# Two-layer trunk: gated recurrence, attention and Strassen squared-ReLU MLPs

A Trainium2 kernel in Tile, and a series of changes to it. Each change is traced through the code, then its result is given.

Weights and stored hidden blocks pass through `Stream`: the sync queue loads an item into a buffer of tag `ws`, Scalar copies it to a rounded `hi`, and Vector computes the remainder `lo`, so that `mm3` forms each product from three matmuls into PSUM. In the MLPs each quad of four items is first combined by `sums`, and `Quads` runs seven products per unit or step, with the seventh delayed into the following one. In timed mode every product calls `ws.flush()`, which emits pending `low` work from `los` until 4 cost units are spent, then counts `ws.now` up and calls `ws.pump()`, which loads, sums and splits further items. The counters `ns`, `cap` and `lag` bound how many raw buffers and split tiles are in use and how long an item waits after its load. Hidden units are stored to `hid` by the Scalar queue and read back as `a` items for the second matrix.

## The inputs

The reference program's inputs, by name, type and shape:

~~~text
x: float32 [1, 1024, 1024]
c: float32 [1, 1024]
ada_w: float32 [2, 1024, 6144]
ada_b: float32 [2, 6144]
norm1_g: float32 [2, 1024]
norm2_g: float32 [2, 1024]
mlp_w1: float32 [2, 1024, 4096]
mlp_w2: float32 [2, 4096, 1024]
lru_w_in: float32 [1, 1024, 2816]
lru_conv_w: float32 [1, 4, 1408]
lru_conv_b: float32 [1, 1408]
lru_gate_a_w: float32 [1, 16, 88, 88]
lru_gate_a_b: float32 [1, 1408]
lru_gate_x_w: float32 [1, 16, 88, 88]
lru_gate_x_b: float32 [1, 1408]
lru_lambda: float32 [1, 1408]
lru_w_out: float32 [1, 1408, 1024]
kv_norm_g: float32 [1024]
kv_ada_w: float32 [1024, 2048]
kv_ada_b: float32 [2048]
kv_w: float32 [1024, 2048]
k_norm_g: float32 [64]
attn_w_q: float32 [1, 1024, 1024]
q_norm_g: float32 [1, 64]
rel_bias: float32 [1, 16, 257]
attn_w_o: float32 [1, 1024, 1024]
~~~

## The kernel

This version passes the check below. Parts that the changes do not touch are left out, as marked.

~~~python
from contextlib import ExitStack
import concourse.bass as bass
import concourse.tile as tile
from concourse import mybir
from concourse.masks import make_identity
from concourse._compat import with_exitstack
F32 = mybir.dt.float32
F32R = mybir.dt.float32r
AF = mybir.ActivationFunctionType
ALU = mybir.AluOpType
AX = mybir.AxisListType.X
S = 1024
D = 1024
KD = 8
W = 1408
NT = 11
BLK = 88
NH = 16
HD = 64
EPS = 1e-6
HALF = 512
BIG = 1e30
def _done(t):
    return [b for b in range(W // BLK) if (b * BLK + BLK - 1) // 128 == t]
def _pieces(b):
    lo, hi = b * BLK, b * BLK + BLK
    for t in range(lo // 128, (hi - 1) // 128 + 1):
        a, z = max(lo, t * 128), min(hi, t * 128 + 128)
        yield t, slice(a - t * 128, z - t * 128), slice(a - lo, z - lo)
_VEC = {}
# ... lines 31 to 37 left out
NVEC = _off
STEPS = range(16)
PROD = [(0, 0, "B11", 0, True), (0, 1, "T1", 1, True), (1, 0, "T2", 0, False),
        (1, 1, "B22", 1, False), (2, 1, "B21", 2, True), (2, 0, "T3", 0, False),
        (3, 0, "T4", 0, False)]
HID = ["B11", "T2", "T1", "B22", "B21", "T3", "T4", "B12"]
HLOADS = [("B11", "T1"), ("T2", "B22"), ("B21", "T3"), ("T4",)]
NAMES = [x[2] for x in PROD]
class Stream:
    def __init__(self, nc, slot, wh, ws):
        self.nc, self.slot, self.wh, self.ws, self.ns = nc, slot, wh, ws, 7
        self.items = []
        self.loaded = self.raw = self.ring = self.pos = self.now = 0
        self.queue = {"p": [], "w": [], "a": [], "u": []}
        self.live = {"w": 0, "a": 0, "u": 0}
        self.cap = {"w": 8, "a": 0, "u": 3}
        self.lag = {"p": 4, "w": 0, "a": 2, "u": 4}
        self.hold = None
        self.used = -1
        self.stop = ()
        self.timed = self.early = self.strict = False
        self.stored = set()
        self.los, self.jobs = [], []
    def item(self, loads, parts, to="w", rows=128, raw=True, after=None, use=None,
             dep=None):
        it = dict(loads=loads, parts=parts, to=to, rows=rows, raw=raw, after=after, use=use, dep=dep,
                  n=len(self.items), at=0, op=[], left=1 if use else len(parts), need=[],
                  cost=sum(1 if one else 2 for _, _, one in parts))
        self.items.append(it)
        self.queue[to].append(it)
        return it
    def add(self, src, n, use=None):
        if use is None:
            return self.item([(0, n, src)], [(0, n, False)], rows=src.shape[0])
        prev = self.items[-1] if self.items else None
        return self.item([(0, n, src)], [], to="u", after=prev, use=lambda t: use(t[:, :n]))
    def add_quad(self, a11, a12, a21, a22, n, eng):
        both = (0, 2 * n, False)
        its = [self.item([(0, n, a11)], [both]), self.item([], [both]),
               self.item([(n, n, a12)], [both]),
               self.item([(0, n, a21), (n, n, a22)], [(n, n, True)])]
        def sums():
            x0, x1, x2, x3 = (it["st"] for it in its)
            a, b = slice(0, n), slice(n, 2 * n)
            for out, in0, in1, op in ((x0[:, b], x3[:, a], x3[:, b], ALU.add),
                                      (x2[:, a], x3[:, a], x0[:, a], ALU.subtract),
                                      (x1[:, a], x2[:, a], x3[:, b], ALU.add),
                                      (x1[:, b], x2[:, b], x1[:, a], ALU.subtract)):
                eng.tensor_tensor(out=out, in0=in0, in1=in1, op=op)
        pre = dict(its[3], parts=[], use=lambda t: sums(), left=1, raw=None, need=[its[3]], at=0)
        self.queue["p"].append(pre)
        for it in its:
            it["need"] = [pre]
        return its
    def interleave(self, n):
        q = self.queue["w"]
        a, b = q[-n : -n // 2], q[-n // 2 :]
        q[-n:] = [x for two in zip(a, b) for x in two]
    def load(self, most=None):
        while self.loaded < (len(self.items) if self.hold is None else self.hold):
            it = self.items[self.loaded]
            if most is not None and it["n"] >= most:
                return
            if it["dep"] is not None and it["dep"] not in self.stored:
                return
            if it["raw"]:
                if self.raw >= self.ns:
                    return
                self.raw += 1
            else:
                if self.live["u"] >= self.cap["u"]:
                    return
                self.live["u"] += 1
            it["ring"] = it["raw"] and self.ring < 7
            if it["ring"]:
                self.ring += 1
                st = self.ws.tile([128, 1024], F32, name=f"ws{it['n']}", tag="ws")
            else:
                st = self.slot()
            for o, n, src in it["loads"]:
                dst = st[: src.shape[0], o : o + n]
                if len(src.shape) == 3:
                    dst = dst.rearrange("p (a b) -> p a b", b=src.shape[2])
                self.nc.sync.dma_start(dst, src)
            it["st"], it["tick"] = st, self.now
            self.loaded += 1
    def ready(self, it, kind, most):
        if it["n"] >= self.loaded or (most is not None and it["n"] >= most):
            return False
        if any(x["left"] and x["raw"] is None for x in it["need"]):
            return False
        if self.timed:
            t = self.items[it["n"]]["tick"]
            if self.now < t + self.lag[kind]:
                return False
        elif it["after"] is not None and it["after"]["left"]:
            return False
        if it["use"]:
            return not self.timed or kind == "p" or self.used < self.now
        return self.live[it["to"]] + (1 if it["parts"][it["at"]][2] else 2) <= self.cap[it["to"]]
    def step(self, it):
        it["left"] -= 1
        if it["use"]:
            if it["raw"] is None and self.strict:
                los, self.los = self.los, []
                for low in los:
                    low[2]()
            it["use"](it["need"][0]["st"] if it["raw"] is None else it["st"])
            self.used = self.now
            self.at(0 if self.early else 2, self.release, it)
        else:
            c0, n, one = it["parts"][it["at"]]
            rows, src = it["rows"], it["st"][: it["rows"], c0 : c0 + n]
            def tile(what):
                if it["to"] == "a":
                    return self.slot(F32R)
                return self.wh.tile([128, 1024], F32R, name=f"{what}{it['n']}", tag="wh")
            early, hi = self.early, tile("wh")
            hi, lo = (hi[:, 0:n], hi[:, n : 2 * n]) if one else (hi, tile("wl"))
            self.nc.scalar.activation(out=hi[:rows, :n], in_=src, func=AF.Copy)
            it["at"] += 1
            def low():
                self.nc.vector.tensor_tensor(
                    out=lo[:rows, :n], in0=src, in1=hi[:rows, :n].bitcast(F32), op=ALU.subtract)
                it["op"].append((hi, lo))
                it["hi"], it["lo"] = it["op"][0]
                if not early and len(it["op"]) == len(it["parts"]):
                    self.at(2, self.release, it)
            self.live[it["to"]] += 1 if one else 2
            if self.timed:
                self.los.append((self.now - 1, n / HALF, low))
            else:
                low()
            if early and not it["left"]:
                self.release(it)
    def release(self, it):
        if it["raw"]:
            self.raw -= 1
            self.ring -= it["ring"]
        elif it["raw"] is False:
            self.live["u"] -= 1
    def at(self, d, f, *a):
        if self.timed and d:
            self.jobs.append((self.now + d, f, a))
        else:
            f(*a)
    def run(self):
        while True:
            due = [x for x in self.jobs if x[0] <= self.now]
            if not due:
                return
            for x in due:
                self.jobs.remove(x)
                x[1](*x[2])
    def late(self, cost, low):
        if self.timed:
            self.los.append((self.now, cost, low))
        else:
            low()
    def flush(self, most=4):
        keep = []
        for low in self.los:
            if most <= 0 or low[0] == self.now:
                keep.append(low)
                continue
            most -= low[1]
            low[2]()
        self.los = keep
    def tick(self, most=4):
        self.run()
        self.flush(most)
        self.now += 1
        self.pump()
    def drain(self):
        while self.jobs or self.los:
            jobs, self.jobs = self.jobs, []
            for _, f, a in jobs:
                f(*a)
            los, self.los = self.los, []
            for low in los:
                low[2]()
    def pump(self, most=None):
        more = True
        while more:
            more = False
            self.load(most)
            for kind, q in self.queue.items():
                if q and kind not in self.stop and self.ready(q[0], kind, most):
                    more = True
                    self.step(q[0])
                    if not q[0]["left"]:
                        q.pop(0)
    def next(self):
        while self.items[self.pos]["to"] != "w":
            self.pos += 1
        it = self.items[self.pos]
        self.pos += 1
        assert self.timed or "hi" in it, "split not emitted"
        return it
    def free(self, to, n):
        self.live[to] -= n
        self.pump()
    def done(self, it):
        self.free(it["to"], it["cost"])
@with_exitstack
def trunk(ctx: ExitStack, tc: tile.TileContext, I, out, dbg=None, stop=None):
    nc = tc.nc
    V, A_, PE, G = nc.vector, nc.scalar, nc.tensor, nc.gpsimd
    cp = ctx.enter_context(tc.tile_pool(name="cp", bufs=1))
    ap_ = ctx.enter_context(tc.tile_pool(name="ap", bufs=38))
    whp = ctx.enter_context(tc.tile_pool(name="whp", bufs=8))
    wsp = ctx.enter_context(tc.tile_pool(name="wsp", bufs=7))
    pp = tc.tile_pool(name="pp", bufs=8, space=bass.MemoryType.PSUM)
    pools = {"b": pp.__enter__()}
    dp = ctx.enter_context(tc.tile_pool(name="dp", bufs=1, space=bass.MemoryType.DRAM))
    cnt = [0]
    def slot(dt=F32, tag="a", shape=(128, 1024)):
        cnt[0] += 1
        return ap_.tile(list(shape), dt, name=f"s{cnt[0]}", tag=tag)
    def bank(shape=(128, 512)):
        cnt[0] += 1
        return pools["b"].tile(list(shape), F32, name=f"b{cnt[0]}", tag="b")
    def hs(half):
        return slice(half * HALF, (half + 1) * HALF)
    def mm3(ps, ah, al, bh, bl, start, stop, more=False):
        PE.matmul(ps, ah, bh, start=start, stop=False, skip_group_check=more)
        PE.matmul(ps, ah, bl, start=False, stop=False, skip_group_check=more)
        return PE.matmul(ps, al, bh, start=False, stop=stop, skip_group_check=more).ins
    def split(src, hi, lo):
        A_.activation(out=hi, in_=src, func=AF.Copy)
        V.tensor_tensor(out=lo, in0=src, in1=hi.bitcast(F32), op=ALU.subtract)
    vec = cp.tile([128, NVEC], F32, name="vec")
    nc.scalar.dma_start(vec, I["vecs"])
    def vc(n, i=0, w=1):
        o = _VEC[n][0] + i
        return vec[:, o : o + w]
    ident = cp.tile([128, 128], F32, name="ident")
    make_identity(nc, ident)
    ones = cp.tile([128, 128], F32, name="ones")
    G.memset(ones, 1.0)
    cb = cp.tile([128, 1024], F32, name="cb")
    mods = [cp.tile([128, 48], F32, name=f"mod{l}") for l in range(2)]
    kvmod = cp.tile([128, 16], F32, name="kvmod")
    aa = cp.tile([128, 40], F32, name="aa")
    ws = Stream(nc, slot, whp, wsp)
    def ada_use(dst, bias, after=None):
        def use(t):
            V.tensor_tensor_reduce(out=t, in0=t, in1=cb, op0=ALU.mult, op1=ALU.add, scale=1.0,
                                   scalar=bias, accum_out=dst)
            if after is not None:
                after()
        return use
    def gain(i, mod, j, g, m, w):
        V.scalar_tensor_tensor(out=aa[:, i * 8 + m : i * 8 + m + w],
                               in0=mod[:, j * 8 + m : j * 8 + m + w], scalar=1.0, in1=g,
                               op0=ALU.add, op1=ALU.mult)
# ... lines 294 to 303 left out
    def part(l, j):
        gi, g = {1: (2 * l, f"n1g{l}"), 4: (2 * l + 1, f"n2g{l}")}.get(j, (None, None))
        return ada_items(ada[l], mods[l], f"ab{l}", j, j * 8, gi, g)
    rest = part(0, 2) + part(0, 4) + part(0, 3) + part(0, 5)
    def some(n):
        for _ in range(n):
            if rest:
                ws.add(*rest.pop(0))
    def gate_item(bs):
        for b in bs:
            if b % 4 == 0:
                ws.add(I["gates"][b // 4], 8 * BLK)
    def w_in(*us):
        for u in us:
            ws.add(I["w_in"][u], 1024)
# ... lines 319 to 323 left out
    for t in range(4, NT):
        w_in(NT + t)
        some({8: 3, 9: 2, 10: 3}.get(t, 0))
        gate_item(_done(t - 1))
        w_in(t)
    gate_item(_done(NT - 1))
    ygd = dp.tile([NT, 128, S], F32, name="ygd")
    ygits = []
    def yg_items(n):
        for _ in range(n):
            k = len(ygits)
            ygits.append(ws.item([(0, S, ygd[k])], [(0, HALF, True), (HALF, HALF, True)], to="a",
                                 dep=k))
    def w_out(c, j):
        kn = 4 if c else 3
        ws.add(I["w_out"][c * 4 + j][:, : kn * 256], kn * 256)
# ... lines 340 to 354 left out
    hid = dp.tile([16, 128, 8, HALF], F32, name="hid")
    hitems = {}
    assert len(rest) == 72
    def ada_late(n):
        for _ in range(n):
            if rest:
                src, _n, use = rest.pop(0)
                ws.item([(0, 1024, src)], [], to="u", raw=False, use=use)
    def hid_item(l, what):
        (p, nm), n = what[0], len(what)
        v, p = p, p % 16
        if n == 1:
            src = hid[p][:, HID.index(nm) : HID.index(nm) + 1]
        elif what[1][0] == v:
            i, d = HID.index(nm), HID.index(what[1][1]) - HID.index(nm)
            src = hid[p][:, i : i + d + 1 : d]
        else:
            src = hid[p : p + 2, :, HID.index(nm)].rearrange("a p b -> p a b")
        it = ws.item([(0, n * HALF, src)], [(x * HALF, HALF, True) for x in range(n)], to="a")
        for x, w in enumerate(what):
            hitems[(l, *w)] = (it, x)
    def mlp_units(l):
        for f in range(4):
            ws.add(I["w1"][l][f], 1024)
        for q in range(2, 16):
            u, v = I["w1"][l][2 * q], I["w1"][l][2 * q + 1]
            ws.add_quad(u[:, :512], u[:, 512:], v[:, :512], v[:, 512:], 512, V)
            ada_late(0 if l or q in (2, 14, 15) else 2 if q == 3 else 4 if q < 9 else 3)
        ws.interleave(8)
        for s in STEPS[: 16 if l else 15]:
            def quad(s):
                c = slice(s * 128, s * 128 + 512)
                ws.add_quad(*(I["w2"][l][s % 4][x][:, c] for x in range(4)), 512,
                            G if s > 1 else V)
            if s == 0:
                for nm in NAMES:
                    hid_item(l, [(0, nm), (1, nm)])
                    hid_item(l, [(2, nm), (3, nm)])
                    if nm == "B11":
                        quad(0)
                    elif nm == "T3":
                        quad(1)
            elif s > 1:
                quad(s)
            if l or s < 14:
                if s < 15:
                    for nms in HLOADS:
                        hid_item(l, [(s + 4, nm) for nm in nms])
        if l == 0:
            for e in range(2):
                ws.add(I["w2t"][e], 1024)
            hid_item(l, [(18, "B11"), (18, "B12")])
            hid_item(l, [(18, "B22"), (18, "B21")])
            hid_item(l, [(16, "B12"), (17, "B12")])
            hid_item(l, [(15, "B12")])
    mlp_units(0)
    for g in range(2):
# ... lines 412 to 422 left out
    class Norm:
        def __init__(self, h, a, sh):
            self.h, self.a, self.sh = h, a, sh
            self.acc = None
            self.r = slot()
            self.hh, self.hl = [None] * KD, [None] * KD
        def sq(self, k, cols, lag=1):
            n = cols.stop - cols.start
            if self.acc is None:
                self.acc = slot()
            if k == 0:
                A_.activation(out=self.acc[:, cols], in_=self.h[k][:, cols], func=AF.Square)
            else:
                t = slot()
                A_.activation(out=t[:, :n], in_=self.h[k][:, cols], func=AF.Square)
                ws.at(lag, lambda: V.tensor_tensor(out=self.acc[:, cols], in0=self.acc[:, cols],
                                                   in1=t[:, :n], op=ALU.add))
        def mm(self, half, ps=None):
            ps = ps or bank()
            for j in range(4):
                o = half * HALF + j * 128
                PE.matmul(ps[:, j : j + 1], self.acc[:, o : o + 128], ones[:, 0:1], start=True,
                          stop=True)
            cnt[0] += 1
            q = cp.tile([128, 16], F32, name=f"q{cnt[0]}", tag="q", bufs=2)
# ... lines 448 to 456 left out
        def bc(self, half, ps=None):
            ps = ps or bank()
            PE.matmul(ps, ones, self.dg[:, :HALF], start=True, stop=True)
            A_.activation(out=self.r[:, hs(half)], in_=ps, func=AF.Copy)
        def mod(self, half, ks):
            modulate(self, ks, half, self.h, self.r, self.a, self.sh)
# ... lines 463 to 476 left out
    class NormS(Norm):
        def __init__(self, h, a, sh):
            super().__init__(h, a, sh)
            self.op = {}
            cnt[0] += 1
            self.dram = dp.tile([KD, 128, S], F32, name=f"hsp{cnt[0]}")
        def sq(self, k, cols, lag=1):
            nc.sync.dma_start(self.dram[k][:, cols], self.h[k][:, cols])
            super().sq(k, cols, lag)
        def mod(self, half, ks):
            ts = [self.h[k][:, hs(half)] for k in ks]
            for k, t in zip(ks, ts):
                V.scalar_tensor_tensor(out=t, in0=t, scalar=self.a[:, k : k + 1],
                                       in1=self.r[:, hs(half)], op0=ALU.mult, op1=ALU.mult)
            def parts():
                for k, t in zip(ks, ts):
                    A_.activation(out=t, in_=t, func=AF.Identity, bias=self.sh[:, k : k + 1])
                    self.part(t, f"B{1 + k // 4}{1 + half}", k % 4)
            ws.at(1, parts)
        def part(self, src, name, k):
            o = slot(F32R)
            hi, lo = o[:, :HALF], o[:, HALF:]
            A_.activation(out=hi, in_=src, func=AF.Copy)
            def low():
                V.tensor_tensor(out=lo, in0=src, in1=hi.bitcast(F32), op=ALU.subtract)
                self.op[name, k] = (hi, lo)
            ws.late(1, low)
        def sums(self, k):
            assert all((f"B{a}{b}", k) in self.op for a in (1, 2) for b in (1, 2))
            x, y = self.h[k], self.h[k + 4]
            a, b = hs(0), hs(1)
            for out, in0, in1 in ((y[:, b], x[:, b], y[:, b]), (x[:, b], x[:, b], x[:, a]),
                                  (x[:, a], x[:, a], y[:, b]), (y[:, a], y[:, a], x[:, a])):
                V.tensor_tensor(out=out, in0=in0, in1=in1, op=ALU.subtract)
            for src, nm in ((x[:, b], "T1"), (x[:, a], "T2"), (y[:, b], "T3"), (y[:, a], "T4")):
                ws.at(1, self.part, src, nm, k)
    def rsqrt(v, s, y, u):
        A_.activation(out=s, in_=v, func=AF.Sqrt)
        V.reciprocal(out=y, in_=s)
        V.tensor_tensor(out=u, in0=y, in1=y, op=ALU.mult)
        V.tensor_tensor(out=u, in0=u, in1=v, op=ALU.mult)
        V.tensor_scalar(out=u, in0=u, scalar1=-0.5, scalar2=1.5, op0=ALU.mult, op1=ALU.add)
        V.tensor_tensor(out=y, in0=y, in1=u, op=ALU.mult)
    def proj(it, half, hh, hl):
        ps = bank()
        for k in range(KD):
            c = slice(k * 128, (k + 1) * 128)
# ... lines 524 to 526 left out
    class Quads:
        def __init__(self):
            self.late = None
        def product(self, x, its, bk, n, mov, read, after):
            w, e, nm, b, new = PROD[x]
            it = its[w]
            for k in range(n):
                c = slice((e * n + k) * 128, (e * n + k) * 128 + 128)
                mh, ml = mov[nm, k]
                mm3(bk[b], it["hi"][:, c], it["lo"][:, c], mh, ml, new and k == 0, k == n - 1,
                    True)
            read(x, bk[b])
            ws.flush()
            after(x)
            if x in (1, 3, 5, 6):
                ws.live["w"] -= it["cost"]
            ws.now += 1
            ws.pump()
        def end(self):
            if self.late is not None:
                late, self.late = self.late, None
                self.product(6, *late)
        def step(self, *a):
            a = (a[0], [bank() for _ in range(3)], *a[1:])
            for x in range(6):
                self.product(x, *a)
                if x == 1:
                    self.end()
            self.late = a
        def pair(self, *two):
            two = [(a[0], [bank(), bank(), None], *a[1:]) for a in two]
            for x in (0, 2, 4):
                for n, a in enumerate(two):
                    if x == 4:
                        a[1][2] = bank()
                    self.product(x, *a)
                    self.product(x + 1, *a)
                    if x == 0 and n == 0:
                        self.end()
            self.product(6, *two[0])
            self.late = two[1]
    def tail(its, body, nrm):
        for n, it in enumerate(its):
            for m in body(n, it, 0):
                if nrm:
                    nrm.sq(m, hs(0))
        for n, it in enumerate(its):
            for m in body(n, it, 1):
                if nrm:
                    nrm.sq(m, hs(1))
            ws.done(it)
            if nrm:
                if n == 0:
                    nrm.mm(0)
                elif n == 1:
                    nrm.bc(0)
                    nrm.mod(0, (0, 1))
                elif n < len(its) - 1:
                    nrm.mod(0, (2, 3, 4))
                else:
                    nrm.mod(0, range(5 if n == 3 else 2, KD))
    def head(k, nrm, more=False):
        if more and k < 4:
            nrm.mod(0, (k + 4,))
        if k == 1:
            nrm.mm(1)
        elif k == 2:
            nrm.bc(1)
            ws.at(1, nrm.mod, 1, (0, 1))
            ws.at(2, nrm.mod, 1, (2, 3))
        elif k == 4:
            nrm.mod(1, (4, 5))
            ws.at(1, nrm.mod, 1, (6, 7))
    def dump(name, tiles):
        if dbg and name in dbg:
            for k, t in enumerate(tiles):
                nc.sync.dma_start(dbg[name][k], t if t.dtype == F32 else t.bitcast(F32))
    order = ExitStack()
# ... lines 605 to 607 left out
    def load_x(half):
        for k in range(KD):
            nc.sync.dma_start(xt[k][:, hs(half)], I["xT"][k][:, hs(half)])
    def load_ada(k):
        for j in (1, 0):
            t = slot()
            nc.sync.dma_start(t, ada[0][j * 8 + k])
            st.append(t)
# ... lines 616 to 627 left out
    sp = cp.tile([128, 8 * 16], F32, name="sp")
# ... lines 629 to 650 left out
    def ada_k(k):
        for j in (1, 0):
            ada_use(mods[0][:, j * 8 + k : j * 8 + k + 1], vc("ab0", j * 8 + k))(st.pop(0))
        gain(0, mods[0], 1, vc("n1g0", k), k, 1)
    def sq_b(*ks):
        for k in ks:
            n1.sq(k, hs(1))
    def normed(half, *ks):
        for k in ks:
            V.tensor_tensor(out=xt[k][:, hs(half)], in0=xt[k][:, hs(half)],
                            in1=n1.r[:, hs(half)], op=ALU.mult)
# ... lines 662 to 668 left out
    def lows(k, half):
        t, hi, lo = (a[k][:, hs(half)] for a in (xt, n1.hh, n1.hl))
        V.tensor_tensor(out=lo, in0=t, in1=hi.bitcast(F32), op=ALU.subtract)
# ... lines 672 to 748 left out
    def tick():
        ws.tick(2)
    xc, xb, yg, ym, xraw, R = {}, {}, {}, {}, {}, {}
    def gelu(t, pss):
        yg[t] = slot()
        for half, ps in enumerate(pss):
            A_.activation(out=yg[t][:, hs(half)], in_=ps, func=AF.Gelu_apprx_tanh)
    def xr_out(t, half, ps):
        if half == 0:
            xraw[t], xc[t] = slot(), slot()
        A_.activation(out=xc[t][:, hs(half)], in_=ps, func=AF.Identity,
                      scale=vc("cw", 3 * NT + t), bias=vc("cb", t))
        A_.activation(out=xraw[t][:, hs(half)], in_=ps, func=AF.Copy)
    def conv(t):
        xr, y = xraw.pop(t), xc[t]
        for d in (1, 2, 3):
            V.scalar_tensor_tensor(out=y[:, d:], in0=xr[:, : S - d],
                                   scalar=vc("cw", (3 - d) * NT + t), in1=y[:, d:],
                                   op0=ALU.mult, op1=ALU.add)
    def copies(t):
        for b in _done(t):
            x = slot()
            for u, ps, bs in _pieces(b):
                G.dma_start(x[bs], xc[u][ps])
            xb[b] = [x]
    def split_hi(t):
        for b in _done(t):
            hi = slot(F32R)
            A_.activation(out=hi[:BLK], in_=xb[b][0][:BLK], func=AF.Copy)
            xb[b].append(hi)
# ... lines 779 to 785 left out
    def conved(t):
        conv(t)
        at(1, copies, t)
        late = t > 2
        at(4 if late else 3, split_hi, t)
        at(5 if late else 4, split_lo, t)
# ... lines 792 to 811 left out
    def tanhs(bs):
        for b in bs:
            R[b].append(slot()[:BLK])
            A_.activation(out=R[b][2], in_=R[b][0], func=AF.Tanh, scale=n4[:BLK, b : b + 1])
# ... lines 816 to 822 left out
    def scan(b):
        r, x, tau, v = R.pop(b)
        V.scalar_tensor_tensor(out=v, in0=r, scalar=1.0, in1=v, op0=ALU.add, op1=ALU.mult)
        V.scalar_tensor_tensor(out=r, in0=r, scalar=1.0, in1=tau, op0=ALU.add, op1=ALU.mult)
        V.tensor_scalar(out=r, in0=r, scalar1=-1.0, scalar2=1.0, op0=ALU.mult, op1=ALU.add)
        at(1, scan2, b, r, x, tau, v)
    def scan2(b, r, x, tau, v):
        V.tensor_tensor(out=v, in0=v, in1=x, op=ALU.mult)
        V.tensor_tensor_scan(out=tau, data0=r, data1=v, initial=0.0, op0=ALU.mult, op1=ALU.add)
        at(1, ycopy, b, tau)
# ... lines 833 to 839 left out
    def gated(u):
        y, g = ym.pop(u), yg.pop(u)
        V.tensor_tensor(out=g, in0=g, in1=y, op=ALU.mult)
        at(1, nc.sync.dma_start, ygd[u], g)
        at(3, ws.stored.add, u)
# ... lines 845 to 864 left out
    def xr(t):
        proj2(ws.next(), lambda half, ps: xr_out(t, half, ps))
        conved(t)
    def gate(t):
        pss = []
        proj2(ws.next(), lambda half, ps: pss.append(ps))
        at(0, gelu, t, pss)
# ... lines 872 to 897 left out
    def load_h(n):
        for _ in range(n):
            h.append(slot())
            nc.sync.dma_start(h[-1], I["xT"][len(h) - 1])
# ... lines 902 to 910 left out
    def into_h(m, half, ps):
        V.scalar_tensor_tensor(out=h[m][:, hs(half)], in0=ps, scalar=g1[:, m : m + 1],
                               in1=h[m][:, hs(half)], op0=ALU.mult, op1=ALU.add)
    chunks = [(half, e) for half in range(2) for e in range(2)]
    for j in range(4):
# ... lines 916 to 919 left out
        for c, ys in enumerate((ygits[:3], ygits[3:7])):
            for ps, (half, e) in zip(pss, chunks):
                part_of(ps, its[c], e, half, ys, c == 0, c == 1)
                if c:
                    into_h(2 * j + e, half, ps)
                elif j == 0 and half == 0:
                    load_h(2)
                tick()
# ... lines 928 to 931 left out
    ws.cap["a"] = 8
    its = [ws.next() for _ in range(4)]
    def chunk(j, half, e):
        m, ps = 2 * j + e, bank()
        part_of(ps, its[j], e, half, ygits[7:], True, True)
        into_h(m, half, ps)
        at(int(m < KD - 1), n2.sq, m, hs(half), int(m < KD - 2))
# ... lines 939 to 942 left out
    for j in range(4):
        for e in range(2):
            chunk(j, 1, e)
            n = 2 * j + e
            if n == 1:
                n2.mm(0)
            elif n == 3:
                n2.bc(0)
            elif n > 3:
                n2.mod(0, (n - 4,))
            ws.tick()
# ... lines 954 to 958 left out
    if stop == "mixer":
        return
    def mlp(l, h, nrm, nxt, last=None):
        with ExitStack() as given:
            if l:
                given.enter_context(tc.manual_schedule())
            ws.timed = ws.early = True
            h = mlp_body(l, h, nrm, nxt, last)
            ws.drain()
            ws.timed = ws.early = False
        if l == 0:
            order.close()
        return h
    def mlp_body(l, h, nrm, nxt, last):
        g2 = mods[l][:, 40:48]
        def store(p, ca, cb_):
            f = "p (a b) -> p a b"
            def squares():
                if l == 0 and p in (0, 1, 2, 15):
                    nc.scalar.dma_start(hid[p][:, 0:8:7], ca.rearrange(f, a=2))
                else:
                    nc.scalar.dma_start(hid[p][:, 0:1], ca[:, hs(0)].unsqueeze(1))
                nc.scalar.dma_start(hid[p][:, 3:5], cb_.rearrange(f, a=2))
            def sums():
                a, b = hs(0), hs(1)
                for out, in0, in1 in ((cb_[:, a], ca[:, b], cb_[:, a]),
                                      (ca[:, b], ca[:, b], ca[:, a]),
                                      (ca[:, a], ca[:, a], cb_[:, a]),
                                      (cb_[:, b], cb_[:, b], ca[:, a])):
                    V.tensor_tensor(out=out, in0=in0, in1=in1, op=ALU.subtract)
            def rest_():
                nc.scalar.dma_start(hid[p][:, 1:3], ca.rearrange(f, a=2))
                nc.scalar.dma_start(hid[p][:, 5:7], cb_.rearrange(f, a=2))
            for d, job in zip({12: (2, 3, 4), 13: (2, 3, 4), 14: (2, 4, 10), 15: (6, 8, 13)}.get(p, (2, 4, 8)),
                              (squares, sums, rest_)):
                ws.at(d, job)
        def relu2(t, src=None):
            A_.activation(out=t, in_=t if src is None else src, func=AF.Relu)
            A_.activation(out=t, in_=t, func=AF.Square)
        its = [ws.next() for _ in range(4)]
        ps = [bank() for _ in its]
        hk = [(slot(), slot()) for _ in range(2)]
        place = {(0, 0): (0, 0), (0, 1): (0, 1), (1, 1): (1, 0), (1, 0): (1, 1)}
        def out(f, half, ps):
            x, y = place[f % 2, half]
            t = hk[f // 2][x][:, hs(y)]
            relu2(t, ps)
        def plain(ps, it, k, half):
            c = slice(k * 128, (k + 1) * 128)
            mh, ml = nrm.op[f"B{1 + k // 4}{1 + half}", k % 4]
            mm3(ps, it["hi"][:, c], it["lo"][:, c], mh, ml, k == 0, k == KD - 1)
        ws.ns = 6
        for k in range(KD + 1):
            for f, it in enumerate(its):
                for x in ([k] if k < KD else []) if f < 3 else [6, 7] if k == KD else range(k - 2, k - 1):
                    if x >= 0:
                        plain(ps[f], it, x, 0)
            ws.flush()
            head(k, nrm, l == 0)
            ws.stop = ("p",) if k < 5 else ()
            if k == 7:
                for f in range(3):
                    out(f, 0, ps[f])
            elif k == 8:
                out(3, 0, ps[3])
                nrm.sums(0)
            if k:
                ws.tick()
        for f, it in enumerate(its):
            ps = bank()
            for k in range(KD):
                plain(ps, it, k, 1)
                if k == 3:
                    if f < 3:
                        nrm.sums(f + 1)
                    ws.tick()
            out(f, 1, ps)
            ws.done(it)
            if f % 2:
                store(f // 2, *hk[f // 2])
            ws.tick()
        ws.ns = 7
        h = [None] * KD
        def reload(*ks):
            for k in ks:
                h[k] = slot()
                nc.sync.dma_start(h[k], nrm.dram[k])
        ws.strict = True
        quads = Quads()
        def hidden(p):
            ca, cb_ = slot(), slot()
            spots = (ca[:, hs(0)], cb_[:, hs(0)], ca[:, hs(1)], ca[:, hs(1)], ca[:, hs(0)],
                     cb_[:, hs(0)], cb_[:, hs(1)])
            def read(x, ps, spots=spots):
                t = spots[x]
                if x < 3:
                    A_.activation(out=t, in_=ps, func=AF.Copy)
                elif x < 6:
                    V.tensor_tensor(out=t, in0=t, in1=ps, op=ALU.add)
                    ws.at(1, relu2, t)
                else:
                    relu2(t, ps)
            def after(x, p=p, ca=ca, cb_=cb_):
                ws.run()
                if x == 6:
                    store(p, ca, cb_)
                if (p, x) == (15, 0):
                    ws.lag["p"] = 2
                if p == 15:
                    ws.cap["a"] = 4 * x + 4
                    if x == 3:
                        reload(0, 1)
            return [ws.next() for _ in range(4)], 4, nrm.op, read, after
        for p in range(2, 14):
            quads.step(*hidden(p))
        quads.pair(hidden(14), hidden(15))
        if nxt is not None:
            nxt.h = h
        def add(m, half, ps):
            t = h[m][:, hs(half)]
            V.scalar_tensor_tensor(out=t, in0=ps, scalar=g2[:, m : m + 1], in1=t, op0=ALU.mult,
                                   op1=ALU.add)
        finals = []
        def final():
            while finals:
                m, half = finals.pop(0)
                if last is not None:
                    last(h, (m,), half)
                else:
                    nxt.sq(m, hs(half))
        def operand(p, nm):
            it, x = hitems[l, p, nm]
            return it["op"][x]
        class Operands:
            def __init__(self, s):
                self.s = s
            def __getitem__(self, at):
                return operand(self.s + at[1], at[0])
        for s in STEPS[: 16 if l else 15]:
            m1, m2 = 2 * (s % 4), 2 * (s % 4) + 1
            spots = ((m1, 0), (m2, 1), (m1, 1), (m1, 1), (m1, 0), (m2, 1), (m2, 0))
            def read(x, ps, s=s, spots=spots):
                final()
                add(*spots[x], ps)
                if s > 11 and x > 2:
                    finals.append(spots[x])
            def after(x, s=s):
                ws.run()
                if x == 3 and s < 3:
                    reload(2 + 2 * s, 3 + 2 * s)
                if x == 6 and s in (1, 9):
                    ws.ns, ws.strict = 8 if s == 1 else 7, False
                if s < 15:
                    ws.live["a"] -= 4 if l == 0 and s == 14 and NAMES[x][0] == "T" else 1
            quads.step([ws.next() for _ in range(4)], 4, Operands(s), read, after)
        quads.end()
        final()
        ws.ns = 7
        if l == 0:
            its = [ws.next() for _ in range(2)]
            kinds = (("B11", "B21"), ("B12", "B22"))
            def plain2(ps, e, half, ks):
                for k in ks:
                    c = slice(k * 128, (k + 1) * 128)
                    mh, ml = operand(15 + k // 2, kinds[half][k % 2])
                    mm3(ps, its[e]["hi"][:, c], its[e]["lo"][:, c], mh, ml, k == 0, k == KD - 1)
            for e in range(2):
                ps = bank()
                plain2(ps, e, 0, range(4))
                final()
# ... lines 1129 to 1132 left out
                ws.tick()
            ps = bank()
            plain2(ps, 0, 1, range(4))
            nxt.mm(0)
# ... lines 1137 to 1142 left out
            nxt.mod(0, (0, 1, 2))
            ps = bank()
            plain2(ps, 1, 1, range(KD))
            ws.done(its[1])
# ... lines 1147 to 1157 left out
    hsp = dp.tile([KD, 128, S], F32, name="hsp")
# ... lines 1159 to 1163 left out
    ssq = cp.tile([128, 2, 8, 16], F32, name="ssq")
# ... lines 1165 to 1189 left out
    def kvmodulate(ks):
        for half in range(2):
            modulate(KV, ks, half, h, n3.r, aa[:, 32:40], kvmod[:, 0:8])
# ... lines 1193 to 1197 left out
    rqk = cp.tile([128, 2, 8, 16], F32, name="rqk")
    gqk, gk = (cp.tile([128, HD], F32, name=n) for n in ("gqk", "gk"))
# ... lines 1200 to 1230 left out
    pp = tc.tile_pool(name="pa", bufs=4, space=bass.MemoryType.PSUM)
    ps2 = tc.tile_pool(name="ps2", bufs=2, space=bass.MemoryType.PSUM)
# ... lines 1233 to 1243 left out
        def view(t):
            return t.rearrange("p (n q) -> p n q", n=4)
# ... lines 1246 to 1251 left out
    LAY = {1: (0, 0), 0: (0, 1), 2: (1, 0), 3: (1, 1), 5: (2, 0), 4: (2, 1)}
    prep = {}
    def prepare(hd, part):
        p, e = hd // 2, hd % 2
        res = prep.setdefault(hd, {})
        if part < 2:
            nm, src = (("k", kt_), ("q", qt))[part]
            dup = wsp.tile([128, 1024], F32 if part == 0 else F32R, name=f"d{nm}{hd}", tag="ws")
# ... lines 1260 to 1270 left out
            hi = whp.tile([128, 1024], F32R, name=f"t{nm}{hd}", tag="wh")
            if nm == "k":
                lo = whp.tile([128, 1024], F32R, name=f"l{nm}{hd}", tag="wh")
# ... lines 1274 to 1288 left out
        v2 = whp.tile([128, 1024], F32R, name=f"v{hd}", tag="wh")
# ... lines 1290 to 1302 left out
    def widths(i):
        return 128 * min(3, max(0, i - 1))
    def scores(hd, j):
        R = prep[hd]
        bn = bns[hd % 2]
        ptile = []
        sm = cp.tile([128, 8], F32, name=f"sm{hd}_{j}", tag="sm", bufs=4)
        for e in range(2):
# ... lines 1311 to 1314 left out
            sc = pools["s"].tile([128, 1024], F32, name=f"sc{cnt[0]}", tag="s")
# ... lines 1316 to 1363 left out
    def values(hd, j, n):
        R = prep[hd]
# ... lines 1366 to 1396 left out
    N = len(todo)
    LAG = 3
# ... lines 1399 to 1416 left out
    pp = ctx.enter_context(tc.tile_pool(name="pz", bufs=8, space=bass.MemoryType.PSUM))
# ... lines 1418 to 1423 left out
    def oproj(m, it, half):
        ps = proj(it, half, oh, ol)
        V.scalar_tensor_tensor(out=h[m][:, hs(half)], in0=ps, scalar=g1b[:, m : m + 1],
                               in1=h[m][:, hs(half)], op0=ALU.mult, op1=ALU.add)
        return [m]
# ... lines 1429 to 1437 left out
    def last(h, ms, half):
        for m in ms:
            nc.sync.dma_start(out[m][:, hs(half)], h[m][:, hs(half)])
    mlp(1, h, n4_, None, last)
def layouts(inputs):
    import numpy as np
    g = {k: np.asarray(v) for k, v in inputs.items()}
    C = np.ascontiguousarray
    L = {}
    L["xT"] = C(g["x"][0].T.reshape(8, 128, 1024))
    def col(v):
        return v.reshape(-1, 128).T
    def blk(v):
        a = np.zeros((128, 16), np.float32)
        a[:BLK] = v.reshape(16, BLK).T
        return a
    v = np.zeros((128, NVEC), np.float32)
    def put(n, a):
        o, w = _VEC[n]
        assert a.shape == (128, w), (n, a.shape)
        v[:, o : o + w] = a
# ... lines 1459 to 1475 left out
    def units(w, k, n):
        kk, nn = w.shape
        return w.reshape(kk // (128 * k), k, 128, nn // n, n).transpose(0, 3, 2, 1, 4).reshape(
            -1, 128, k * n)
# ... lines 1480 to 1491 left out
    def grouped(w):
        u = units(w, 2, 512)
        return u.reshape(4, -1, 128, 1024).transpose(1, 0, 2, 3).reshape(-1, 128, 1024)
# ... lines 1495 to 1501 left out
OUT = (8, 128, 1024)
TCARGS = dict(schedule_with_timeline_sim=True)
def kernel(**inputs):
# ... lines 1505 to 1508 left out
    L = layouts(inputs)
    nc = _bacc.Bacc("TRN2", target_bir_lowering=False, num_devices=1, dynamic_dma_scratch_size=1024)
    arrays, I = {}, {}
    for n, a in L.items():
        arrays[f"in_{n}_dram"] = a
        I[n] = nc.dram_tensor(f"in_{n}_dram", a.shape, mybir.dt.from_np(a.dtype),
                              kind="ExternalInput").ap()
    out = nc.dram_tensor("out_0_dram", OUT, F32, kind="ExternalOutput").ap()
# ... lines 1517 to 1522 left out
~~~

## The check

Each version is built for the chip and then run in the instruction-level simulator with its race detector on. The run must end, and the outputs must be finite and agree with the reference within bounds. A version can fail by a data race (a PSUM bank conflict among them), a semaphore race, a deadlock, NaN or inf, wrong values, a read of memory that it has not written, or a refusal by the build. The simulator fills memory that was never written with NaN and refuses most reads of bytes that still belong to an earlier tile. Tile gives a tile its slot at its first write; tiles of one tag take their slots in the order in which the code first writes them, while other ready work may be reordered; a deadlock over slots is found when the kernel is built.

## Change 1, to the kernel above

~~~diff
--- before.py
+++ after.py
@@ -84,7 +84,8 @@
                                       (x1[:, a], x2[:, a], x3[:, b], ALU.add),
                                       (x1[:, b], x2[:, b], x1[:, a], ALU.subtract)):
                 eng.tensor_tensor(out=out, in0=in0, in1=in1, op=op)
-        pre = dict(its[3], parts=[], use=lambda t: sums(), left=1, raw=None, need=[its[3]], at=0)
+        pre = dict(its[3], parts=[], use=lambda t: sums(), left=1, raw=None, need=[its[3]], at=0,
+                   mine=eng is self.nc.vector)
         self.queue["p"].append(pre)
         for it in its:
             it["need"] = [pre]
@@ -138,7 +139,7 @@
     def step(self, it):
         it["left"] -= 1
         if it["use"]:
-            if it["raw"] is None and self.strict:
+            if it["raw"] is None and self.strict and it["mine"]:
                 los, self.los = self.los, []
                 for low in los:
                     low[2]()
@@ -385,7 +386,7 @@
             def quad(s):
                 c = slice(s * 128, s * 128 + 512)
                 ws.add_quad(*(I["w2"][l][s % 4][x][:, c] for x in range(4)), 512,
-                            G if s > 1 else V)
+                            G if s else V)
             if s == 0:
                 for nm in NAMES:
                     hid_item(l, [(0, nm), (1, nm)])
@@ -995,6 +996,9 @@
         def relu2(t, src=None):
             A_.activation(out=t, in_=t if src is None else src, func=AF.Relu)
             A_.activation(out=t, in_=t, func=AF.Square)
+        def relu2_pool(t):
+            A_.activation(out=t, in_=t, func=AF.Relu)
+            G.tensor_tensor(out=t, in0=t, in1=t, op=ALU.mult)
         its = [ws.next() for _ in range(4)]
         ps = [bank() for _ in its]
         hk = [(slot(), slot()) for _ in range(2)]
@@ -1049,13 +1053,13 @@
             ca, cb_ = slot(), slot()
             spots = (ca[:, hs(0)], cb_[:, hs(0)], ca[:, hs(1)], ca[:, hs(1)], ca[:, hs(0)],
                      cb_[:, hs(0)], cb_[:, hs(1)])
-            def read(x, ps, spots=spots):
+            def read(x, ps, p=p, spots=spots):
                 t = spots[x]
                 if x < 3:
                     A_.activation(out=t, in_=ps, func=AF.Copy)
                 elif x < 6:
                     V.tensor_tensor(out=t, in0=t, in1=ps, op=ALU.add)
-                    ws.at(1, relu2, t)
+                    ws.at(1, relu2 if p < 14 else relu2_pool, t)
                 else:
                     relu2(t, ps)
             def after(x, p=p, ca=ca, cb_=cb_):
~~~

The change moves the sums of `quad(1)` to the Pool engine, skips the strict flush of `los` for Pool sums, and squares three blocks of units 14 and 15 there. Two things are to be checked: whether no pending `low` sits on the Vector queue behind work that waits for Pool sums, and whether no square in `relu2_pool` queues behind sums whose loads depend on it.

`flush` emits `los` in list order, and `ready` refuses a quad's items while its sums are outstanding, so lows that read those sums are appended after them. Quad(1)'s fourth item loads when `cap["a"]` reaches 24, after product 5 of unit 15: at 20, two T3 items, two of quad(0) and three of quad(1) fill `ns` 7. With `lag["p"]` 2 the Pool sums follow after product 0 of step 0. One low is pending then, that of quad(0)'s fourth item. The next `flush` puts it on Vector, behind adds that wait only for step 0's matmuls and the reloads of `h`. It needs one earlier Scalar copy, runs, and frees the slot which the sums' `x1` takes.

The squares belong to products 3, 4 and 5 of units 14 and 15, and `ws.at(1, ...)` runs each in the next product's `after`. The last is emitted in `self.product(6, *two[0])`, one product before quad(1)'s sums. Quads 2 to 15 and quad(0) sum on `V`, so all six squares precede the layer's first Pool sums and wait only for their Scalar `Relu`.

Verdict: it passes the check.

Result: the version passed the check.

## Change 2, on top of change 1

~~~diff
--- before.py
+++ after.py
@@ -380,8 +380,7 @@
         for q in range(2, 16):
             u, v = I["w1"][l][2 * q], I["w1"][l][2 * q + 1]
             ws.add_quad(u[:, :512], u[:, 512:], v[:, :512], v[:, 512:], 512, V)
-            ada_late(0 if l or q in (2, 14, 15) else 2 if q == 3 else 4 if q < 9 else 3)
-        ws.interleave(8)
+            ada_late(0 if l or q == 2 else 2 if q in (3, 15) else 3)
         for s in STEPS[: 16 if l else 15]:
             def quad(s):
                 c = slice(s * 128, s * 128 + 512)
@@ -996,9 +995,6 @@
         def relu2(t, src=None):
             A_.activation(out=t, in_=t if src is None else src, func=AF.Relu)
             A_.activation(out=t, in_=t, func=AF.Square)
-        def relu2_pool(t):
-            A_.activation(out=t, in_=t, func=AF.Relu)
-            G.tensor_tensor(out=t, in0=t, in1=t, op=ALU.mult)
         its = [ws.next() for _ in range(4)]
         ps = [bank() for _ in its]
         hk = [(slot(), slot()) for _ in range(2)]
@@ -1053,13 +1049,13 @@
             ca, cb_ = slot(), slot()
             spots = (ca[:, hs(0)], cb_[:, hs(0)], ca[:, hs(1)], ca[:, hs(1)], ca[:, hs(0)],
                      cb_[:, hs(0)], cb_[:, hs(1)])
-            def read(x, ps, p=p, spots=spots):
+            def read(x, ps, spots=spots):
                 t = spots[x]
                 if x < 3:
                     A_.activation(out=t, in_=ps, func=AF.Copy)
                 elif x < 6:
                     V.tensor_tensor(out=t, in0=t, in1=ps, op=ALU.add)
-                    ws.at(1, relu2 if p < 14 else relu2_pool, t)
+                    ws.at(1, relu2, t)
                 else:
                     relu2(t, ps)
             def after(x, p=p, ca=ca, cb_=cb_):
~~~

The change drops `interleave(8)`, spreads the `ada_late` items over later quads, and returns the squares of units 14 and 15 to the Scalar engine. Two things are to be checked: whether every `it["hi"]` that `pair` reads is set under `cap["w"]` in plain quad order, and whether the late `u` tiles fit the 38 `ap` buffers beside `ca`, `cb_` and `nrm.op`.

`it["hi"]` is assigned inside `low`, so a split counts only once flushed. Entering `pair`, `live["w"]` is 8: unit 13's fourth item (1) and unit 14's four (2+2+2+1). Product 1 of unit 14 frees 2, and that pump splits unit 15's first item. Product 6 of unit 13 comes next; its `flush` has 4 units for this one low of cost 2, and product 0 of unit 15 reads it afterwards. Product 1 of unit 15 frees 2 for its second item, three products ahead of product 2. Product 3 of unit 14 frees 2, giving room for the third and fourth (8), read at products 4 and 6.

`load` returns at `self.live["u"] >= self.cap["u"]`, so 3 `u` tiles is the bound wherever the 37 items stand. `PROD` names seven of the `nrm.op` blocks, 28 tiles, and `ca`, `cb_` of three units add 6: 37 of 38. Quad 15's two items load after product 1 of unit 13 and, with `lag["u"]` 4 and `used` set by quad 15's sums after product 4, are used after its product 5 and product 0 of unit 14, before unit 15's `ca` is first written.

Verdict: it passes the check.

Result: the version passed the check.

## Change 3, to the kernel above

~~~diff
--- before.py
+++ after.py
@@ -55,7 +55,7 @@
         self.hold = None
         self.used = -1
         self.stop = ()
-        self.timed = self.early = self.strict = False
+        self.timed = self.early = False
         self.stored = set()
         self.los, self.jobs = [], []
     def item(self, loads, parts, to="w", rows=128, raw=True, after=None, use=None,
@@ -89,10 +89,6 @@
         for it in its:
             it["need"] = [pre]
         return its
-    def interleave(self, n):
-        q = self.queue["w"]
-        a, b = q[-n : -n // 2], q[-n // 2 :]
-        q[-n:] = [x for two in zip(a, b) for x in two]
     def load(self, most=None):
         while self.loaded < (len(self.items) if self.hold is None else self.hold):
             it = self.items[self.loaded]
@@ -138,10 +134,6 @@
     def step(self, it):
         it["left"] -= 1
         if it["use"]:
-            if it["raw"] is None and self.strict:
-                los, self.los = self.los, []
-                for low in los:
-                    low[2]()
             it["use"](it["need"][0]["st"] if it["raw"] is None else it["st"])
             self.used = self.now
             self.at(0 if self.early else 2, self.release, it)
@@ -379,8 +371,7 @@
         for q in range(2, 16):
             u, v = I["w1"][l][2 * q], I["w1"][l][2 * q + 1]
             ws.add_quad(u[:, :512], u[:, 512:], v[:, :512], v[:, 512:], 512, V)
-            ada_late(0 if l or q in (2, 14, 15) else 2 if q == 3 else 4 if q < 9 else 3)
-        ws.interleave(8)
+            ada_late(0 if l or q == 2 else 2 if q in (3, 15) else 3)
         for s in STEPS[: 16 if l else 15]:
             def quad(s):
                 c = slice(s * 128, s * 128 + 512)
@@ -392,9 +383,7 @@
                     hid_item(l, [(2, nm), (3, nm)])
                     if nm == "B11":
                         quad(0)
-                    elif nm == "T3":
-                        quad(1)
-            elif s > 1:
+            else:
                 quad(s)
             if l or s < 14:
                 if s < 15:
@@ -553,18 +542,6 @@
                 if x == 1:
                     self.end()
             self.late = a
-        def pair(self, *two):
-            two = [(a[0], [bank(), bank(), None], *a[1:]) for a in two]
-            for x in (0, 2, 4):
-                for n, a in enumerate(two):
-                    if x == 4:
-                        a[1][2] = bank()
-                    self.product(x, *a)
-                    self.product(x + 1, *a)
-                    if x == 0 and n == 0:
-                        self.end()
-            self.product(6, *two[0])
-            self.late = two[1]
     def tail(its, body, nrm):
         for n, it in enumerate(its):
             for m in body(n, it, 0):
@@ -989,7 +966,7 @@
             def rest_():
                 nc.scalar.dma_start(hid[p][:, 1:3], ca.rearrange(f, a=2))
                 nc.scalar.dma_start(hid[p][:, 5:7], cb_.rearrange(f, a=2))
-            for d, job in zip({12: (2, 3, 4), 13: (2, 3, 4), 14: (2, 4, 10), 15: (6, 8, 13)}.get(p, (2, 4, 8)),
+            for d, job in zip((2, 4, 13) if p == 14 else (6, 8, 13) if p == 15 else (2, 4, 8),
                               (squares, sums, rest_)):
                 ws.at(d, job)
         def relu2(t, src=None):
@@ -1043,9 +1020,8 @@
             for k in ks:
                 h[k] = slot()
                 nc.sync.dma_start(h[k], nrm.dram[k])
-        ws.strict = True
         quads = Quads()
-        def hidden(p):
+        for p in range(2, 16):
             ca, cb_ = slot(), slot()
             spots = (ca[:, hs(0)], cb_[:, hs(0)], ca[:, hs(1)], ca[:, hs(1)], ca[:, hs(0)],
                      cb_[:, hs(0)], cb_[:, hs(1)])
@@ -1068,10 +1044,7 @@
                     ws.cap["a"] = 4 * x + 4
                     if x == 3:
                         reload(0, 1)
-            return [ws.next() for _ in range(4)], 4, nrm.op, read, after
-        for p in range(2, 14):
-            quads.step(*hidden(p))
-        quads.pair(hidden(14), hidden(15))
+            quads.step([ws.next() for _ in range(4)], 4, nrm.op, read, after)
         if nxt is not None:
             nxt.h = h
         def add(m, half, ps):
@@ -1107,7 +1080,7 @@
                 if x == 3 and s < 3:
                     reload(2 + 2 * s, 3 + 2 * s)
                 if x == 6 and s in (1, 9):
-                    ws.ns, ws.strict = 8 if s == 1 else 7, False
+                    ws.ns = 8 if s == 1 else 7
                 if s < 15:
                     ws.live["a"] -= 4 if l == 0 and s == 14 and NAMES[x][0] == "T" else 1
             quads.step([ws.next() for _ in range(4)], 4, Operands(s), read, after)
~~~

The change removes `strict`, `interleave` and `pair`, runs units 2 to 15 through `quads.step`, loads `quad(1)` in its own step, and re-times `ada_late` and `store`. Two things are to be checked: whether no Vector `sums` waits for a load whose buffer is freed only by a `low` queued behind it, and whether `hid` blocks 14 and 15 are written before the loads that read them.

`product` calls `ws.flush()` before `ws.pump()`. In the units, one split of cost 2 is appended after product 3; product 4 flushes it, and the sums of the quad two units on are emitted in that product's pump, in unit 2 in product 5's. Quad(0)'s fourth item loads after product 5 of unit 14, and its sums follow product 1 of unit 15, whose `flush` cleared the four B11 lows. Quad(1) stands behind step 0's `hid` items; its fourth item loads after product 6 of unit 15 at `cap["a"]` 28. The flushes of products 2 and 3 of step 0 clear 4 units and 1, then the sums are emitted. `los` is empty each time, so the seven unreleased items, `x1` included, fit the seven slots.

`store` for unit 14 ends 13 products after its product 6, and for unit 15 in step 2. Blocks 14 and 15 belong to the `hid` items of steps 10 and 11. Those load only after step 8's items are split, 28 + 9×7 = 91 parts; with 28 allowed and one freed per product, that takes 63 products of `w2`.

Verdict: it passes the check.

Result: the version passed the check.

## Change 4, to the kernel above

~~~diff
--- before.py
+++ after.py
@@ -1072,6 +1072,7 @@
         for p in range(2, 14):
             quads.step(*hidden(p))
         quads.pair(hidden(14), hidden(15))
+        ws.strict = False
         if nxt is not None:
             nxt.h = h
         def add(m, half, ps):
@@ -1107,7 +1108,7 @@
                 if x == 3 and s < 3:
                     reload(2 + 2 * s, 3 + 2 * s)
                 if x == 6 and s in (1, 9):
-                    ws.ns, ws.strict = 8 if s == 1 else 7, False
+                    ws.ns = 8 if s == 1 else 7
                 if s < 15:
                     ws.live["a"] -= 4 if l == 0 and s == 14 and NAMES[x][0] == "T" else 1
             quads.step([ws.next() for _ in range(4)], 4, Operands(s), read, after)
~~~

The change clears `ws.strict` right after `pair` instead of at the end of the second `w2` step. Two things are to be checked: whether Vector `sums` of `quad(0)` or `quad(1)` emitted after that point wait for no load whose buffer needs a `low` still in `los`, and whether the remaining lows are emitted by `flush` before the products that read their operands.

`if early and not it["left"]: self.release(it)` gives back the count at the Scalar copy, while `low` has yet to read the buffer. After product 5 of unit 15, `los` holds 8 units: two B21 lows, quad(0)'s third item (2) and four T3 lows; quad(1)'s fourth item loads in that pump. `self.product(6, *two[0])` flushes 4, then splits quad(0)'s fourth item, leaving 5. Product 0 of step 0 flushes the four T3 lows. In its pump `lag["p"]` 2 is met, and with `strict` cleared quad(1)'s sums go out while that one low stays in `los`.

The seven `ws` slots are held by quad(0)'s fourth item, quad(1)'s first, third and fourth, two T4 items and step 0's first `hid` item. `x1` has no load; the third `eng.tensor_tensor` of `sums` writes it first and waits for a slot. Each is freed only after Vector work emitted later; the pending low is the first of these lows, and the next `flush` puts it on Vector behind that instruction. `tc.manual_schedule()` keeps Vector's instructions in the order written, so neither moves.

The second place is not reached: that low was due eight products before product 6 of step 0 reads it.

Verdict: it deadlocks.

Result: the version deadlocked.

~~~text
DeadlockException: Deadlock detected!
Tile ws187_5873 (needed by I-5962, InstTensorTensor from kernel.py::86) is waiting for a slot of tag 'ws' of pool 'wsp' (bufs=7); all of that tag's slots are held by ws175_5658, ws186_5848, ws188_5878, ws189_5904, ws190_5909, ws191_5915, ws192_5938.
If the tiles on a line above must be live at the same time, raise bufs= for their tag or give some of them another tag.
  line 1518, in kernel: with _tile.TileContext(nc, **TCARGS) as tc:
~~~

## Change 5, on top of change 2

~~~diff
--- before.py
+++ after.py
@@ -380,21 +380,20 @@
         for q in range(2, 16):
             u, v = I["w1"][l][2 * q], I["w1"][l][2 * q + 1]
             ws.add_quad(u[:, :512], u[:, 512:], v[:, :512], v[:, 512:], 512, V)
-            ada_late(0 if l or q == 2 else 2 if q in (3, 15) else 3)
+            ada_late(0 if l or q in (2, 14, 15) else 2 if q == 3 else 4 if q < 9 else 3)
+        ws.interleave(8)
         for s in STEPS[: 16 if l else 15]:
             def quad(s):
                 c = slice(s * 128, s * 128 + 512)
                 ws.add_quad(*(I["w2"][l][s % 4][x][:, c] for x in range(4)), 512,
-                            G if s else V)
+                            G if s > 1 else V)
             if s == 0:
                 for nm in NAMES:
                     hid_item(l, [(0, nm), (1, nm)])
                     hid_item(l, [(2, nm), (3, nm)])
                     if nm == "B11":
                         quad(0)
-                    elif nm == "T3":
-                        quad(1)
-            elif s > 1:
+            else:
                 quad(s)
             if l or s < 14:
                 if s < 15:
~~~

The change restores `interleave(8)` and the earlier `ada_late` counts, returns `quad(1)` to the Vector engine, and lists it after all first-step `hid` items. Two things are to be checked: whether the Vector sums of `quad(1)` wait for no buffer freed by Vector work queued behind them, and whether its splits set `it["hi"]` before step 1 reads them, given `cap["a"]` and `ns`.

`mine=eng is self.nc.vector` is true for quad(1) again, and `ws.strict` is not cleared before `x == 6` of step 1. Seven raw items may be unreleased, so quad(1)'s fourth item loads once step 0's first `hid` item is split: 30 `a` parts, less the two freed by products 0 and 1 of step 0, which is the 28 that product 6 of unit 15 allows. With `lag["p"]` 2 the sums come after product 3 of step 0, while `strict` holds. `step` therefore empties `los` first. Every released buffer has its `low` ahead on Vector, and the seven unreleased items, `x1` among them, fit `bufs=7`.

`live["w"]` enters step 0 at 8: unit 15's fourth item and quad(0)'s 7. Product 1 frees 2, unit 15's product 6 frees 1 and product 3 frees 2, leaving 3; the same pump splits quad(1)'s first two items (7). Product 4's `flush` starts with the first item's low, so `it["hi"]` is set two products before product 0 of step 1. Product 5 frees 2 for the remaining items (8).

Verdict: it passes the check.

Result: the version passed the check.

## Change 6, on top of change 1

~~~diff
--- before.py
+++ after.py
@@ -139,10 +139,6 @@
     def step(self, it):
         it["left"] -= 1
         if it["use"]:
-            if it["raw"] is None and self.strict and it["mine"]:
-                los, self.los = self.los, []
-                for low in los:
-                    low[2]()
             it["use"](it["need"][0]["st"] if it["raw"] is None else it["st"])
             self.used = self.now
             self.at(0 if self.early else 2, self.release, it)
@@ -380,8 +376,7 @@
         for q in range(2, 16):
             u, v = I["w1"][l][2 * q], I["w1"][l][2 * q + 1]
             ws.add_quad(u[:, :512], u[:, 512:], v[:, :512], v[:, 512:], 512, V)
-            ada_late(0 if l or q in (2, 14, 15) else 2 if q == 3 else 4 if q < 9 else 3)
-        ws.interleave(8)
+            ada_late(0 if l or q == 2 else 2 if q in (3, 15) else 3)
         for s in STEPS[: 16 if l else 15]:
             def quad(s):
                 c = slice(s * 128, s * 128 + 512)
~~~

The change deletes the flush of `los` ahead of Vector sums, drops `interleave(8)`, and spreads `ada_late` over later quads, keeping `pair` and `relu2_pool`. Two things are to be checked: whether no Vector `sums` waits for a load whose buffer is freed only by a `low` emitted after it, and whether the splits for units 14 and 15 set `it["hi"]` before `pair` reads them.

`ws.flush()` stands before `ws.pump()` in `product`, and the sums are emitted in the pump. In units 2 to 13 a quad's fourth item loads after product 1, and `lag["p"]` 4 places its sums after product 4, in unit 2 after product 5. Between them only one item is split, after product 3, and product 4's `flush` takes its cost of 2. For quad(0), the fourth item loads after product 0 of unit 15, where four B11 parts are split. Product 1 flushes those 4 units and splits unit 15's second item (2); product 2 of unit 14 flushes that, and quad(0)'s sums follow in its pump with `los` empty. Quad(1) sums on Pool, so the one low left then goes to Vector freely.

`live["w"]` is 8 when `pair` starts: 1 for unit 13's fourth item and 7 for all of unit 14. Product 1 of unit 14 frees 2 for unit 15's first item; its low leaves in the `flush` of unit 13's product 6, just before product 0 of unit 15. The second is split after product 1 of unit 15, the third and fourth after product 3 of unit 14, each before its first reader.

Verdict: it passes the check.

Result: the version passed the check.

## Change 7, on top of change 3

~~~diff
--- before.py
+++ after.py
@@ -951,10 +951,7 @@
         def store(p, ca, cb_):
             f = "p (a b) -> p a b"
             def squares():
-                if l == 0 and p in (0, 1, 2, 15):
-                    nc.scalar.dma_start(hid[p][:, 0:8:7], ca.rearrange(f, a=2))
-                else:
-                    nc.scalar.dma_start(hid[p][:, 0:1], ca[:, hs(0)].unsqueeze(1))
+                nc.scalar.dma_start(hid[p][:, 0:8:7], ca.rearrange(f, a=2))
                 nc.scalar.dma_start(hid[p][:, 3:5], cb_.rearrange(f, a=2))
             def sums():
                 a, b = hs(0), hs(1)
~~~

The change makes `squares` store both halves of `ca` into blocks 0 and 7 of `hid[p]` for every unit and layer. Two things are to be checked: whether the writes of `ca` in `sums` wait for the wider store without closing a cycle between the Scalar and Vector queues, and whether `ca[:, hs(1)]` holds its finished `relu2` result when `squares` runs.

`store` queues `squares`, `sums` and `rest_` at rising delays: (2, 4, 8), (2, 4, 13) for unit 14 and (6, 8, 13) for unit 15. `sums` on Vector writes `ca[:, b]` second and `ca[:, a]` third; the latter already waited for the first store, and now `ca[:, b]` waits for the same transfer. That transfer waits for Scalar activations, and through them for Vector adds emitted products earlier. Scalar waits for `sums` only in `rest_`, which is issued later. The chain activations, `squares`, `sums`, `rest_` runs one way. Block 7 is "B12" in `HID` and overlaps none of 1:3, 3:5 and 5:7.

`spots` gives `ca[:, hs(1)]` to products 2 and 3: a Scalar copy, then a Vector add with `ws.at(1, relu2, t)`, which runs in product 4's `after`. `store` is called in product 6's `after`, and `squares` runs at least two products later. In units 0 and 1, `place[0, 1]` sends `out` with `half` 1 to that half through `relu2` before `store`. Nothing else writes it until `sums`, so the finished block is stored.

Verdict: it passes the check.

Result: the version passed the check.

## Change 8, on top of change 1

~~~diff
--- before.py
+++ after.py
@@ -157,15 +157,16 @@
             hi, lo = (hi[:, 0:n], hi[:, n : 2 * n]) if one else (hi, tile("wl"))
             self.nc.scalar.activation(out=hi[:rows, :n], in_=src, func=AF.Copy)
             it["at"] += 1
+            pool = it.get("pool") == it["at"]
             def low():
-                self.nc.vector.tensor_tensor(
+                (self.nc.gpsimd if pool else self.nc.vector).tensor_tensor(
                     out=lo[:rows, :n], in0=src, in1=hi[:rows, :n].bitcast(F32), op=ALU.subtract)
                 it["op"].append((hi, lo))
                 it["hi"], it["lo"] = it["op"][0]
                 if not early and len(it["op"]) == len(it["parts"]):
                     self.at(2, self.release, it)
             self.live[it["to"]] += 1 if one else 2
-            if self.timed:
+            if self.timed and not pool:
                 self.los.append((self.now - 1, n / HALF, low))
             else:
                 low()
@@ -374,6 +375,7 @@
         it = ws.item([(0, n * HALF, src)], [(x * HALF, HALF, True) for x in range(n)], to="a")
         for x, w in enumerate(what):
             hitems[(l, *w)] = (it, x)
+        return it
     def mlp_units(l):
         for f in range(4):
             ws.add(I["w1"][l][f], 1024)
@@ -390,7 +392,7 @@
             if s == 0:
                 for nm in NAMES:
                     hid_item(l, [(0, nm), (1, nm)])
-                    hid_item(l, [(2, nm), (3, nm)])
+                    hid_item(l, [(2, nm), (3, nm)])["pool"] = 2
                     if nm == "B11":
                         quad(0)
                     elif nm == "T3":
~~~

The change sends the second part's `low` of each `(2, nm), (3, nm)` item to the Pool engine and emits it at once instead of through `los`. Two things are to be checked: whether `it["op"]` still receives part 0 before part 1, as `operand` indexes it, and whether no such subtraction on Pool queues behind quad sums whose loads need the buffer it reads.

`pool = it.get("pool") == it["at"]` is evaluated after `it["at"] += 1`, so it is false for part 0 and true for part 1. Part 0's `low` is appended to `los`; part 1's runs inside `step`. `pump` takes one part per pass and never calls `flush`. After product 0 of unit 15 `cap["a"]` is 4, so both B11 items, four parts, are split in one pump. Unit 2's low waits for the next product's `flush`, while unit 3's executes `it["op"].append((hi, lo))` at once. `it["op"]` therefore holds unit 3 at index 0 and unit 2 at index 1.

`hid_item` recorded `(it, 0)` for unit 2 and `(it, 1)` for unit 3, and `operand` returns `it["op"][x]`. Step 0's products hence multiply the weights of unit 2 by the hidden block of unit 3 and the reverse. No dependency is violated; the sums are simply of the wrong pairs.

Of these subtractions on Pool, only T4's stands behind quad(1)'s sums. Its buffer was loaded after all of quad(1), and the slot those sums await is freed by a Vector `low`, so that place closes no circle.

Verdict: it gives wrong values.

Result: the version gave wrong values.

~~~text
output 0 (1, 1024, 1024): relative error 7.553e-01 (under 2e-2 is asked for); farthest at (0, 1019, 785): 58.327606201171875 for 3.887446880340576
~~~
